# A change to a kernel

A Trainium2 kernel in raw Bass. Each change is traced through the code before it is run; then its result is given, and at the end why.

## The inputs

From the reference program:

~~~python
D_MODEL = 1024
BATCH = 1
SEQ = 1024
DEPTH = 1
DEC_BATCH = 8
DEC_SEQ = 1
PAST_LEN = 8192
PAGE_SIZE = 128
MIX_WIDTH = D_MODEL
LRU_WIDTH = (3 * MIX_WIDTH) // 8
LRU_HEADS = 6
LRU_HEAD_DIM = LRU_WIDTH // LRU_HEADS
CONV_WIDTH = 4
LRU_C = 8.0
MLSTM_WIDTH = (3 * MIX_WIDTH) // 8
MLSTM_HEADS = 4
MLSTM_HEAD_DIM = MLSTM_WIDTH // MLSTM_HEADS
MLSTM_CHUNK = 128
POOL_WIDTH = MIX_WIDTH - LRU_WIDTH - MLSTM_WIDTH
POOL_WINDOWS = (2, 4, 8, 16)
POOL_GROUPS = 4
POOL_GROUP_DIM = POOL_WIDTH // POOL_GROUPS
POOL_BUF = 15
D_FF = 4 * D_MODEL
EPS = 1e-6
IN_COLS = 2 * LRU_WIDTH + 4 * MLSTM_WIDTH + 2 * MLSTM_HEADS + POOL_WIDTH
kernel_name = "hybrid_rglru_mlstm_pool_decode_step"
~~~

The reference program's inputs, by name, type and shape:

~~~text
x_prompt: float32 [1, 1024, 1024]
x_sample: float32 [8, 1, 1024]
state_lru_h: float32 [1, 8, 384]
state_lru_conv: float32 [1, 8, 3, 384]
state_mlstm_C: float32 [1, 8, 4, 96, 96]
state_mlstm_n: float32 [1, 8, 4, 96]
state_mlstm_m: float32 [1, 8, 4]
state_pool: float32 [1, 8, 15, 256]
c_prompt: float32 [1, 1024]
c_sample: float32 [8, 1024]
norm1_g: float32 [1, 1024]
norm2_g: float32 [1, 1024]
w_ada: float32 [1, 1024, 6144]
b_ada: float32 [1, 6144]
w_in: float32 [1, 1024, 2568]
conv_w: float32 [1, 4, 384]
conv_b: float32 [1, 384]
lru_wa: float32 [1, 6, 64, 64]
lru_ba: float32 [1, 6, 64]
lru_wx: float32 [1, 6, 64, 64]
lru_bx: float32 [1, 6, 64]
lru_lam: float32 [1, 384]
mlstm_bi: float32 [1, 4]
mlstm_bf: float32 [1, 4]
mlstm_norm_g: float32 [1, 4, 96]
pool_w: float32 [1, 4, 64, 64]
pool_scale: float32 [1, 4, 64]
w_out: float32 [1, 1024, 1024]
w_ff1: float32 [1, 1024, 4096]
w_ff2: float32 [1, 4096, 1024]
final_g: float32 [1024]
~~~

## The kernel

This version passes the check below. Parts that the changes do not touch are left out, as marked.

~~~python
from contextlib import ExitStack
import numpy as np
import concourse.bass as bass
from concourse import mybir
ALU = mybir.AluOpType
ACT = mybir.ActivationFunctionType
AX_X = mybir.AxisListType.X
F32 = mybir.dt.float32
F32R = mybir.dt.float32r
P = 128
D = 1024
SEQ = 1024
DEC = 8
TOK = SEQ + DEC
CH = TOK // 3
NCH = 3
LAST = CH - DEC
KT = D // P
LRU_T = 3
ML_T = 3
POOL_T = 2
HEADS, HD = 4, 96
HV = HD + 1
CONV = 4
WINS = (2, 4, 8, 16)
HALVES = ((0, 64), (64, 128))
PBUF = 15
EPS = 1e-6
LC = 128
NLC = SEQ // LC
ROWS = HEADS * (NLC + 1)
VCOLS = HEADS * HD + 2 * HEADS
FF_BLOCKS = 4
NADA = 6 * KT
AH = KT // 2
NPAIR = NADA // 2
ADA_START = (0, 4, 1, 5, 2, 6, 3, 7)
ADA_FIRST = 2 * len(ADA_START)
N_MIX = 2 * LRU_T + 3 * ML_T + POOL_T
N_KQO = LRU_T + 3 * ML_T
N_OUT = KT
N_FF = FF_BLOCKS * 2 * KT
N_UNITS = N_MIX + N_OUT + N_FF
RAW = 4
FUS = 4
NEG_BIG = -3.0e38
_COLS = {}
# ... lines 48 to 53 left out
NCOLS = _at
UNIT_KIND = [("k", 0), ("k", 1)] + [("xr", t) for t in range(3)] + [("k", 2)] + [("q", t) for t in range(3)] + \
            [("o", t) for t in range(3)] + [("u", t) for t in range(2)] + [("gr", t) for t in range(3)]
KQO = ("k", "q", "o")
def unit_of(kind, t):
    return UNIT_KIND.index((kind, t))
# ... lines 60 to 68 left out
    def refill(key):
        return ("R", raw_at[key] + RAW)
# ... lines 71 to 89 left out
    after = {6: [("G1",)], 7: [("G2",)], 9: [("G3",)], 10: [("LRUC", 0)], 11: [("G4",)],
             12: [("LRUG", 0)], 13: [("LRUA", 0)], 14: [("LRUM", 0)], 15: [("LRUC", 1)],
             17: [("LRUG", 1)], 18: [("LRUA", 1)], 19: [("LRUM", 1)], 20: [("LRUC", 2)],
             22: [("LRUG", 2)], 23: [("LRUA", 2)], 24: [("LRUM", 2)], 25: [("SMA",)],
             26: [("TS",), ("LD", 0)]}
    o = 3 * N_KQO - 3 * ML_T
    for i, at in enumerate((1, 3, 5, 8, 10, 13, 16, 19)):
# ... lines 97 to 99 left out
    for at, steps in ((0, [("SMK",)]), (2, [("SMB", 0)]), (3, [("SMB", 1)]), (7, [("SMB", 2)]), (8, [("SMB", 3)]),
                      (9, [("LDO", 0)]), (10, [("SMC",), ("Y", 0)]), (12, [("Y", 1), ("POOLV", 0)]),
                      (14, [("YS",)]), (15, [("Y", 2), ("POOLV", 1)]), (16, [("Y", 3)]), (17, [("POOL", 0), ("POOLD",)]), (18, [("POOL", 1), ("Y", 4)]),
                      (19, [("Y", 5)]), (21, [("Y", 6)]), (22, [("Y", 7)])):
# ... lines 104 to 115 left out
AUX = ["X0", "X1", "X2", "X3", "X4"]
# ... lines 117 to 119 left out
    def add(key, bank):
        use[key] = (bank, count[bank])
        count[bank] += 1
# ... lines 123 to 157 left out
    def __init__(self, sem):
        self.sem, self.base, self.off = sem, 0, 0
    @property
    def at(self):
        return self.base + self.off
    def enter(self, i, per):
        self.before, self.per = self.at, per
        self.base, self.off = self.before + i * per, 0
    def leave(self, times):
        assert self.off == self.per, (self.off, self.per)
        self.base, self.off = self.before + times * self.per, 0
def norm_target(c, kt):
    return ("HS", 0, SEQ, DEC) if kt == KT else ("H", kt, c * CH, LAST if c == NCH - 1 else CH)
# ... lines 171 to 184 left out
def build(nc, I, O):
# ... lines 186 to 190 left out
    P_MIX = len(pieces)
    P_NORM = NCH * KT + 1
    P_FF = P_MIX + P_NORM
# ... lines 194 to 196 left out
    ADA_ORDER = [k[1] for k in raw_seq if k[0] == "ADA" and k[2] == 0]
    SHIFTED = KT - 2
    PER = NCH * RAW
    N_SQ = NCH * KT
    U_FF = N_MIX + N_OUT
    U_LAST = U_FF + (FF_BLOCKS - 1) * 2 * KT
    U_MID, P_MID = U_FF + 2 * KT, P_FF + NCH * KT
    P_LAST = P_FF + (FF_BLOCKS - 1) * NCH * KT
    N_LD_S = 1 + 4 + 2 * (4 + 1) + 1
    with ExitStack() as ctx:
        SLOT = TOK * 4
        top = [nc.sbuf_base + (-nc.sbuf_base) % 32]
        def region(size):
            a = top[0]
            top[0] += size + (-size) % 32
            return a
        def at(name, shape, off, dt=F32):
            return nc.alloc_sbuf_tensor_at(name, shape, dt, offset=off)
        def new(name, shape, dt=F32):
            return at(name, shape, region(int(np.prod(shape[1:])) * 4), dt)
        rH = top[0]
        H_hi = new("H_hi", [P, KT, TOK], F32R)
        H_lo = new("H_lo", [P, KT, TOK], F32R)
        rY = region(2 * KT * SLOT)
        Y_hi = at("Y_hi", [P, KT, TOK], rY, F32R)
        Y_lo = at("Y_lo", [P, KT, TOK], rY + KT * SLOT, F32R)
        RAWW = new("RAWW", [P, RAW, KT * P])
        W_hi = new("W_hi", [P, 2, KT * P], F32R)
        W_lo = new("W_lo", [P, 2, KT * P], F32R)
        rX = region(KT * SLOT)
        X = at("X", [P, KT, TOK], rX)
# ... lines 228 to 230 left out
        XR = [at(f"XR{t}", [P, SEQ + CONV - 1], slot[3 + t]) for t in range(3)]
        XC, RG = at("XC", [P, TOK], slot[6]), at("RG", [P, TOK], slot[7])
        IG, AG, TH = at("IG", [P, TOK], slot[11]), at("AG", [P, TOK], slot[12]), at("TH", [P, TOK], slot[13])
        BT, MU = at("BT", [P, TOK], slot[14]), at("MU", [P, TOK], slot[15])
        HS = [at(f"HS{t}", [P, TOK], slot[8 + t]) for t in range(3)]
        PA = [at(f"PA{j}", [P, TOK], slot[1 + j]) for j in range(2)]
        PB = [at(f"PB{j}", [P, TOK], slot[6 + j]) for j in range(2)]
        OUTN = at("OUTN", [P, KT, TOK], rY)
        WV_raw = at("WV_raw", [P, KT, VCOLS], rX)
        WV_lo = at("WV_lo", [P, KT, VCOLS], rX + KT * VCOLS * 4, F32R)
        VS = [at(f"VS{b}", [P, HEADS, HV], rX + 2 * KT * VCOLS * 4 + 1568 * b) for b in range(2)]
        inx_at = [rX]
        def inx(name, shape):
            a, size = inx_at[0], int(np.prod(shape[1:])) * 4
            inx_at[0] += size + (-size) % 32
            assert inx_at[0] <= rX + KT * SLOT, name
            return at(name, shape, a)
        K96 = [inx(f"K96_{b}", [HD, HEADS, LC]) for b in range(2)]
        Q96 = [inx(f"Q96_{b}", [HD, HEADS, LC]) for b in range(2)]
        VB = [inx(f"VB{b}", [P, HEADS, HV]) for b in range(2)]
        NM, EX = inx("NM", [P, HEADS, LC]), inx("EX", [P, HEADS, LC])
        KW, CN = inx("KW", [P, HEADS, HD]), inx("CN", [HD, HEADS, HV])
        T1, NUM = inx("T1", [P, HEADS, HV]), inx("NUM", [P, HEADS, HV])
        HM = [inx(f"HM{b}", [P, HEADS, HD]) for b in range(4)]
        OT = inx("OT", [P, ML_T, LC])
        FU = new("FU", [P, FUS, 3 * LC])
        ST = [new(f"ST{b}", [P, TOK]) for b in range(2)]
        rN = region(14 * LC * 4)
        SQ, SS = at("SQ", [P, 2, CH], rN), at("SS", [P, TOK], rN + 2 * CH * 4)
        GT = at("GT", [P, 2, CH], rN)
        CW = KT * (DEC + 1)
        MOD, CTX = new("MOD", [P, NADA, DEC + 1]), new("CTX", [P, CW + 32 - DEC - 1])
        CTS = at("CTS", [P, CW], rH)
        ADS = new("ADS", [P, 2 * P])
        COLS, IDN, ONE = new("COLS", [P, NCOLS]), new("IDN", [P, P]), new("ONE", [P, P])
        EPT, LS = new("EPT", [P, 1]), new("LS", [P, 6, LRU_T])
        XS, OUTC = new("XS", [P, LRU_T, DEC, CONV]), new("OUTC", [P, LRU_T, CONV - 1])
        OUTL = new("OUTL", [P, LRU_T, DEC + 1])
        SG = inx("SG", [P, 3 * ML_T, DEC])
        BDL = at("BDL", [P, 2 * LRU_T, P], slot[0])
        BDP = new("BDP", [P, POOL_T, P])
        UB, UO, UM = new("UB", [P, POOL_T, DEC, PBUF + 1]), new("UO", [P, POOL_T, PBUF]), new("UM", [P, DEC])
        MASK, T8 = inx("MASK", [P, LC]), new("T8", [P, DEC])
        GTE = inx("GTE", [P, 2 * HEADS, NLC + 1])
# ... lines 275 to 277 left out
        GR = at("GR", [ROWS, 14, LC], rN)
        R_I, R_F, R_T, R_U, R_LN, R_C, R_LF, R_BC, R_A, R_INT, R_M, R_NM, R_W, R_EM = range(14)
        GB, M0, SR = new("GB", [ROWS, 2]), new("M0", [ROWS, DEC]), new("SR", [ROWS, DEC, 4])
        MPC, BM, MP = new("MPC", [ROWS, 1]), new("BM", [1, 2 * ROWS]), new("MP", [1, ROWS])
        COL, DECB = inx("COL", [P, 4, ROWS]), inx("DECB", [HD, ROWS])
        SM4 = new("SM4", [P, 8, HEADS])
        VH = HD // 4
        CS, TC = at("CS", [P, VH, HD], slot[11]), at("TC", [P, VH // 4, HD], slot[11] + VH * HD * 4)
# ... lines 286 to 291 left out
        DB = [ctx.enter_context(nc.psum_tensor(f"D{c}", [P, 512], F32)) for c in range(NCH)]
        XB = {n: ctx.enter_context(nc.psum_tensor(n, [P, 512], F32)) for n in AUX}
        def dram(name, shape):
            return nc.dram_tensor(name, shape, F32).ap()
# ... lines 296 to 299 left out
        def col(name, k=0, n=1, p0=0, p1=P):
            a = _COLS[name][0] + k
            return COLS[p0:p1, a:a + n]
        def heads(ap):
            return ap.rearrange("p (h d) -> p h d", h=HEADS)
        def colh(k, c):
            return COL[:, k, :].rearrange("p (h c) -> p h c", c=NLC + 1)[:, :, c]
        def wide(ap, n):
            return ap.unsqueeze(2).to_broadcast([ap.shape[0], ap.shape[1], n])
        def over(ap, n):
            return ap.unsqueeze(1).to_broadcast([ap.shape[0], n, ap.shape[1]])
        def tile(t, i, a, b):
            if isinstance(i, int):
                return t[:, i, a:b]
            return t[:, bass.ds(i, 1), a:b].rearrange("p a n -> p (a n)")
        def sem(name):
            return ctx.enter_context(nc.semaphore(name))
        d_full = [sem(f"dense{c}_full") for c in range(NCH)]
        d_free = [sem(f"dense{c}_free") for c in range(NCH)]
        x_full = {b: sem(f"{b}_full") for b in AUX}
        x_free = {b: sem(f"{b}_free") for b in AUX}
        raw_in = [sem(f"raw{r}_in") for r in range(RAW)]
        w_hi_ready, w_lo_ready = sem("w_hi_ready"), sem("w_lo_ready")
        full_ready = sem("full_ready")
        hi_ready, lo_ready = sem("hi_ready"), sem("lo_ready")
        sq_ready, ss_done = sem("sq_ready"), sem("ss_done")
# ... lines 326 to 333 left out
        ld_xres = [sem(f"ld_xres{m}") for m in range(KT)]
# ... lines 335 to 354 left out
        fin_ready, out_done = sem("fin_ready"), sem("out_done")
        c_out, s_out = sem("c_out"), sem("s_out")
        def st_count(u, b):
            return sum(v % 2 == b and kind in KQO for v, (kind, _) in enumerate(UNIT_KIND[:u]))
        def raw_wait(e, key):
            n = raw_at[key]
            e.wait_ge(raw_in[n % RAW], 16 * (n // RAW + 1))
            return n % RAW
        def raw_slot(u):
            return raw_at[("W", u)] % RAW
        def load_raw(e, n):
            key = raw_seq[n]
            src = I["WADA"][2 * key[1] + key[2]] if key[0] == "ADA" else I["W"][key[1]]
            e.dma_start(RAWW[:, n % RAW, :], src).then_inc(raw_in[n % RAW], 16)
        def raw_used(e, n):
            key = raw_seq[n]
            if key[0] == "W":
                e.wait_ge(w_lo_ready, key[1] + 1)
            elif key[2]:
                wait_full(e, ("ADA", key[1]))
            else:
                e.wait_ge(ada_half, ADA_ORDER.index(key[1]) + 1)
        def mod_ready(e):
            b, n = use[("ADT", NPAIR - 1)]
            e.wait_ge(x_free[b], n + 1)
        def bank(key):
            return XB[use[key][0]]
        def wait_full(e, key):
            b, n = use[key]
            e.wait_ge(x_full[b], n + 1)
        def free(key):
            return x_free[use[key][0]]
        block = ctx.enter_context(nc.Block())
        @block.sync
        def _(sp):
            x_v = I["x"].rearrange("(k p) t -> p k t", p=P)
            def load_x(c):
                sp.dma_start(X0T[:, :, c * CH:(c + 1) * CH], x_v[:, :, c * CH:(c + 1) * CH]).then_inc(ld_x[c], 16)
            def load_o(c):
                sp.dma_start(OT[:], o_d.rearrange("(j p) t -> p j t", p=P)[:, :, c * LC:(c + 1) * LC]).then_inc(ld_o, 16)
# ... lines 395 to 409 left out
            for s in plan:
# ... lines 411 to 462 left out
                elif k == "SMA":
# ... lines 464 to 467 left out
                    sp.dma_start(sr_d.rearrange("b h k -> h b k"), SR[NLC::NLC + 1, :, :]).then_inc(sr_stored, 16)
                    sp.dma_start(O["m_s"], SR[:]).then_inc(out_done, 16)
                    sp.wait_ge(sr_stored, 16)
                    rows = sr_d.rearrange("b h k -> (b h) k")
# ... lines 472 to 501 left out
            def load_residual(m):
                sp.dma_start(X[:, m, :], I["x"][m * P:(m + 1) * P, :]).then_inc(ld_xres[m], 16)
            wait_full(sp, ("A", NLC - 1))
            wait_full(sp, ("U", NLC - 1))
# ... lines 506 to 512 left out
            for m in range(4, KT):
                load_residual(m)
            sp.dma_start(O["m_p"], MP[:]).then_inc(out_done, 16)
            sp.wait_ge(h_ready, LRU_T)
            sp.dma_start(O["lru"], OUTL[:]).then_inc(out_done, 16)
            sp.dma_start(O["conv_p"], OUTC[:]).then_inc(out_done, 16)
            sp.dma_start(O["conv_s"], XS[:]).then_inc(out_done, 16)
            sp.wait_ge(u_small, POOL_T)
            sp.dma_start(O["pool_p"], UO[:]).then_inc(out_done, 16)
            sp.dma_start(O["pool_s"], UB[:]).then_inc(out_done, 16)
            with sp.Fori(0, (N_OUT + N_FF - RAW) // RAW) as g:
                for j in range(RAW):
                    r = (N_MIX + NADA + j) % RAW
                    sp.wait_ge(w_lo_ready, g * RAW + (N_MIX + j + 1))
                    sp.dma_start(RAWW[:, r, :], I["W"][bass.ds(g * RAW + (N_MIX + RAW + j), 1)].rearrange("a p n -> p (a n)")
                                 ).then_inc(raw_in[r], 16)
            sp.wait_ge(w_lo_ready, N_UNITS - RAW + 1)
            sp.dma_start(RAWW[:, (N_UNITS + NADA) % RAW, :], I["W"][N_UNITS - 1]).then_inc(raw_in[(N_UNITS + NADA) % RAW], 16)
            y_v = O["y"].rearrange("(k p) t -> p k t", p=P)
            for c in range(NCH):
                for kt in range(KT):
                    sp.wait_ge(fin_ready, c * KT + kt + 1)
                    sp.dma_start(y_v[:, kt, c * CH:(c + 1) * CH], OUTN[:, kt, c * CH:(c + 1) * CH]).then_inc(out_done, 16)
            sp.wait_ge(s_out, 32)
            sp.wait_ge(out_done, 16 * (7 + NCH * KT))
        def piece_views(where, f):
            kind, kt, t0, n = where
            hi, lo = (Y_hi, Y_lo) if kind in ("Y", "Y3") else (H_hi, H_lo)
            if kind in ("Y3", "HS"):
                w = ML_T if kind == "Y3" else KT
                return hi[:, kt:kt + w, t0:t0 + n], lo[:, kt:kt + w, t0:t0 + n], \
                    FU[:, f, 0:w * n].rearrange("p (j t) -> p j t", j=w)
            return hi[:, kt, t0:t0 + n], lo[:, kt, t0:t0 + n], FU[:, f, 0:n]
        def views(key):
            return piece_views(target[key], full_at[key] % FUS)
        def norm_pieces(c):
            return range(KT + 1 if c == NCH - 1 else KT)
        def norm2_piece(c, kt):
            n = P_MIX + c * KT + kt
            return n, *piece_views(norm_target(c, kt), n % FUS)
        def norm_done(c):
            return (c + 1) * KT + (c == NCH - 1)
        def u_unit(j):
            return N_MIX - LRU_T - POOL_T + j
        def pool_windows(e, j, link):
            U, A, B = ST[u_unit(j) % 2], PA[j], PB[j]
            def doubled(dst, src, by, p0):
                link(e.tensor_tensor(dst[p0:P, by:SEQ], src[p0:P, by:SEQ], src[p0:P, 0:SEQ - by], ALU.add))
                link(e.tensor_copy(dst[p0:P, 0:by], src[p0:P, 0:by]))
# ... lines 562 to 569 left out
            for (p0, p1), src in zip(HALVES, (A, B)):
                link(e.tensor_tensor(src[p0:p1, 0:PBUF], src[p0:p1, 0:PBUF], col("fix", j * PBUF, PBUF, p0, p1), ALU.mult))
        def steps_of(paired=None):
            out = []
            for p in range(2):
                if p == paired:
                    out += [(2 * p + k % 2, k // 2, k % 3, 2 * p + k // 3) for k in range(6)]
                else:
                    out += [(j, c, c, j) for j in (2 * p, 2 * p + 1) for c in range(NCH)]
            return out
        def next_parts(paired):
            out = {}
            for p in range(2):
                if p or paired != 0:
                    out[6 * p] = (2 * p + 1, NCH - 1, 2 * p - 1)
                out[6 * p + 5 if p == paired else 6 * p + 3] = (2 * p + 2, 1 if p == paired else NCH - 1, 2 * p + (p == paired))
            return out
        WOVEN = ([], [], [], range(0, 3), range(3, 6), range(6, KT))
        FF_SLOT = [(P_FF + q) % FUS for q in range(PER)]
        @block.gpsimd
        def _(pool):
            def w_lo(u, raw, s):
                pool.wait_ge(w_hi_ready, u + 1)
                nc.gpsimd.tensor_tensor(W_lo[:, s, :], RAWW[:, raw, :], W_hi[:, s, :].bitcast(F32),
                                        ALU.subtract).then_inc(w_lo_ready, 1)
            def lo(n, hi_v, lo_v, fu_v):
                pool.wait_ge(hi_ready, n + 1)
                nc.gpsimd.tensor_tensor(lo_v, fu_v, hi_v.bitcast(F32), ALU.subtract).then_inc(lo_ready, 1)
            steps = Rise(pool_step)
            def link(ins):
                steps.off += 1
                ins.then_inc(pool_step, 1)
                pool.wait_ge(pool_step, steps.at)
            def add_square(n, c, s):
                pool.wait_ge(sq_ready, n + (N_SQ + 1))
                nc.gpsimd.tensor_tensor(SS[:, c * CH:(c + 1) * CH], SS[:, c * CH:(c + 1) * CH], SQ[:, s, :],
                                        ALU.add).then_inc(ss_done, 1)
                pool.wait_ge(ss_done, n + 1)
            nc.gpsimd.memset(SS[:], 0.0).then_inc(ss_zero, 1)
            for s in plan:
# ... lines 610 to 617 left out
                elif k in ("Y", "YS"):
                    if k == "Y" and s[1] == 0:
                        pool.wait_ge(s_out, 32)
                    lo(full_at[s], *views(s))
                elif k == "POOL":
                    for c in range(NCH):
                        lo(full_at[(*s, c)], *views((*s, c)))
                elif s == ("POOLV", 0):
                    pool.wait_ge(h_ready, LRU_T)
                    for c in range(NCH):
                        pool.wait_ge(d_free[c], u_unit(0) + 1)
                    pool_windows(nc.gpsimd, 0, link)
                    pool.wait_ge(u_kept, 1)
                    U = ST[u_unit(0) % 2]
                    for e, ((p0, p1), src) in enumerate(zip(HALVES, (PA[0], PB[0]))):
                        link(nc.gpsimd.tensor_scalar(src[p0:p1, 0:SEQ], src[p0:p1, 0:SEQ], col("inv_win", 0, 1, p0, p1), None, ALU.mult))
                        nc.gpsimd.tensor_tensor(U[p0:p1, 0:SEQ], src[p0:p1, 0:SEQ], U[p0:p1, 0:SEQ], ALU.subtract).then_inc(u_diff, 1)
                        pool.wait_ge(u_diff, e + 1)
            def clear():
                nc.gpsimd.memset(SS[:], 0.0).then_inc(ss_zero, 1)
            def units(first, g, hidden=None, piece=None, square=None, paired=None, between=None):
                parts = next_parts(paired)
                for q, (j, c, _, _) in enumerate(steps_of(paired)):
                    if q in parts:
                        v = parts[q][0]
                        w_lo(g * RAW + (first + v), (first + v + NADA) % RAW, (first + v) % 2)
                    if hidden is not None:
                        f = hidden * RAW + j
                        lo(piece + q, tile(Y_hi, f, c * CH, (c + 1) * CH),
                           tile(Y_lo, f, c * CH, (c + 1) * CH), FU[:, FF_SLOT[q], 0:CH])
                    if square is not None:
                        add_square(square + q, c, q % 2)
                    if between is not None and q >= 6:
                        between(q - 6)
            clear()
            pool.wait_ge(ss_zero, 2)
            units(N_MIX, 0, square=0)
            def lows(c, kts):
                for kt in kts:
                    lo(*norm2_piece(c, kt))
            units(N_MIX, 1, square=PER, paired=1, between=lambda k: lows(0, WOVEN[k]))
            w_lo(U_FF + 1, (U_FF + 1 + NADA) % RAW, (U_FF + 1) % 2)
            for c in range(1, NCH):
                lows(c, norm_pieces(c))
            clear()
            pool.wait_ge(ss_zero, 3)
            for g in range(KT // RAW):
                units(U_FF, g, hidden=g, piece=g * PER + P_FF, paired=0 if g == 0 else None)
# ... lines 666 to 677 left out
        def _(act):
            step = Rise(act_step)
            def link(ins):
                step.off += 1
                ins.then_inc(act_step, 1)
                act.wait_ge(act_step, step.at)
            def w_hi(u, raw, s, landed, bank=NCH - 1, uses=None):
                act.wait_ge(raw_in[raw], landed)
                if not (isinstance(u, int) and u < 2):
                    act.wait_ge(d_full[bank], u - 1 if uses is None else uses)
                nc.scalar.activation(W_hi[:, s, :], RAWW[:, raw, :], ACT.Copy).then_inc(w_hi_ready, 1)
            def hi(n, hi_v, fu_v):
                act.wait_ge(full_ready, n + 1)
                nc.scalar.activation(hi_v, fu_v, ACT.Copy).then_inc(hi_ready, 1)
            def hi_key(key):
                h, _, f = views(key)
                hi(full_at[key], h, f)
            def hi_norm(n, hi_v, lo_v, fu_v, shift, kt):
                if kt >= SHIFTED:
                    hi(n, hi_v, fu_v)
                else:
                    act.wait_ge(full_ready, n + 1)
                    nc.scalar.activation(hi_v, fu_v, ACT.Identity, bias=MOD[:, shift + kt, 0:1])
                    nc.scalar.activation(fu_v, fu_v, ACT.Identity, bias=MOD[:, shift + kt, 0:1]).then_inc(hi_ready, 1)
            def root(norm, c):
                wait_full(act, norm)
                nc.scalar.activation(SS[:, c * CH:(c + 1) * CH], bank(norm)[:, 0:CH], ACT.Sqrt, bias=EPT[:], scale=1.0 / D
                                     ).then_inc(free(norm), 1)
            act.wait_ge(ld_c, 16)
            nc.scalar.activation(CTS[:], CTX[:, 0:CW], ACT.Sigmoid).then_inc(sig_c, 1)
# ... lines 708 to 713 left out
            for s in plan:
# ... lines 715 to 742 left out
                elif k == "D":
# ... lines 744 to 766 left out
                    else:
                        q = NCH * t + c
                        back = [("D", N_MIX - LRU_T + (q - 2) // NCH, (q - 2) % NCH)] if q >= 2 else [("N", NCH - 1, KT)]
                        act.wait_ge(full_ready, full_at[back[0]] + 1)
                        nc.scalar.activation(GT[:, q % 2, :], src, ACT.Gelu_apprx_tanh).then_inc(d_free[c], 1)
                        hi_key(s)
                elif k == "LRUG":
# ... lines 774 to 823 left out
            def units(first, g, hidden=None, piece=None, square=None, paired=None, between=None):
                parts = next_parts(paired)
                for q, (j, c, bank, v) in enumerate(steps_of(paired)):
                    if q in parts:
                        w, last, use_of = parts[q]
                        w_hi(g * RAW + (first + w), (first + w + NADA) % RAW, (first + w) % 2,
                             g * 16 + 16 * ((first + w + NADA) // RAW + 1), last, g * RAW + (first + use_of + 1))
                    n = g * RAW + (first + v + 1)
                    if hidden is not None:
                        act.wait_ge(d_full[bank], n)
                        act.wait_ge(full_ready, piece + (q - 1))
                        nc.scalar.activation(GT[:, q % 2, :], DB[bank][:, 0:CH], ACT.Relu).then_inc(d_free[bank], 1)
                        hi(piece + q, tile(Y_hi, hidden * RAW + j, c * CH, (c + 1) * CH), FU[:, FF_SLOT[q], 0:CH])
                    if square is not None:
                        act.wait_ge(d_free[bank], n)
                        if square + q >= 2:
                            act.wait_ge(ss_done, square + (q - 1))
                        nc.scalar.activation(SQ[:, q % 2, :], tile(X, g * RAW + j, c * CH, (c + 1) * CH), ACT.Square).then_inc(sq_ready, 1)
                    if between is not None and q >= 6:
                        between(q - 6)
            units(N_MIX, 0, square=0)
            mod_ready(act)
            def roots(n, k):
                for c in {2: (0,), 4: (1,), 5: (2,)}.get(k, ()):
                    root(("NORM", n, c), c)
            def highs(c, kts):
                for kt in kts:
                    hi_norm(*norm2_piece(c, kt), 3 * KT, kt)
            def after_out(k):
                if k < 5:
                    roots(2, k)
                highs(0, WOVEN[k])
            units(N_MIX, 1, square=PER, paired=1, between=after_out)
            u = U_FF + 1
            w_hi(u, (u + NADA) % RAW, u % 2, 16 * ((u + NADA) // RAW + 1))
            root(("NORM", 2, 2), 2)
            for c in range(1, NCH):
                highs(c, norm_pieces(c))
            for g in range(KT // RAW):
                units(U_FF, g, hidden=g, piece=g * PER + P_FF, paired=0 if g == 0 else None)
            with act.Fori(0, KT // RAW) as g:
# ... lines 865 to 875 left out
        def _(dve):
            step = Rise(dve_step)
            V = nc.vector
            def link(ins):
                step.off += 1
                ins.then_inc(dve_step, 1)
                dve.wait_ge(dve_step, step.at)
            def tell(ins, s, n):
                ins.then_inc(s, 1)
                dve.wait_ge(s, n)
            def slot_free(n):
                if not (isinstance(n, int) and n < FUS):
                    dve.wait_ge(lo_ready, n - (FUS - 1))
                return (n % FUS) if isinstance(n, int) else None
            def put_free(ins, key):
                tell(ins, free(key), use[key][1] + 1)
# ... lines 892 to 898 left out
            def modulation(key):
                j, (bk, n) = 2 * key[1], use[key]
                wait_full(dve, key)
                ps = XB[bk][:, 0:32].rearrange("p (e b) -> p e b", e=2)[:, :, 0:DEC + 1]
                put_free(V.tensor_tensor(MOD[:, j:j + 2, :], ps, wide(col("b_ada", j, 2), DEC + 1), ALU.add), key)
                if j // KT in (1, 4):
                    link(V.scalar_tensor_tensor(out=MOD[:, j:j + 2, :], in0=MOD[:, j:j + 2, :], scalar=1.0,
                                                in1=wide(col("g1" if j < 2 * KT else "g2", j % KT, 2), DEC + 1), op0=ALU.add, op1=ALU.mult))
            def normed(x, c, kt, n, shift, scale):
                f = slot_free(n)
                if kt < KT:
                    _, _, a, w = norm_target(c, kt)
                    one = V.scalar_tensor_tensor(out=FU[:, f, 0:w], in0=x[:, kt, a:a + w], scalar=MOD[:, scale + kt, 0:1],
                                                 in1=SS[:, a:a + w], op0=ALU.mult, op1=ALU.mult)
                    if kt >= SHIFTED:
                        link(one)
                        one = V.tensor_scalar(FU[:, f, 0:w], FU[:, f, 0:w], MOD[:, shift + kt, 0:1], None, ALU.add)
                    one.then_inc(full_ready, 1)
                else:
                    v = FU[:, f, 0:KT * DEC].rearrange("p (k b) -> p k b", k=KT)
                    link(V.tensor_tensor(v, x[:, :, SEQ:], over(SS[:, SEQ:], KT), ALU.mult))
                    link(V.tensor_tensor(v, v, MOD[:, scale:scale + KT, 1:], ALU.mult))
                    V.tensor_tensor(v, v, MOD[:, shift:shift + KT, 1:], ALU.add).then_inc(full_ready, 1)
            def inverse_root(norm, c):
                b, n = use[norm]
                dve.wait_ge(x_free[b], n + 1)
                link(V.reciprocal(SS[:, c * CH:(c + 1) * CH], SS[:, c * CH:(c + 1) * CH]))
# ... lines 926 to 937 left out
            for s in plan:
# ... lines 939 to 1057 left out
                    put_free(V.tensor_tensor(KW[:], heads(bank(("KT", c))[:, 0:HEADS * HD]), wide(colh(1, c), HD), ALU.mult), ("KT", c))
# ... lines 1059 to 1061 left out
                elif k == "AB":
                    c = s[1]
                    A, B = ("A", c), ("B", c)
# ... lines 1065 to 1101 left out
                elif k == "POOLV":
# ... lines 1103 to 1106 left out
                    U = ST[u % 2]
# ... lines 1108 to 1119 left out
                elif k == "POOLD":
                    U = ST[u_unit(1) % 2]
# ... lines 1122 to 1138 left out
                elif k == "SMB":
# ... lines 1140 to 1147 left out
                    VQ = VH // 4
# ... lines 1149 to 1166 left out
                    dve.wait_ge(smc_root, 1)
                    link(V.reciprocal(D32[:, 6:7], D32[:, 5:6]))
                    tell(V.tensor_scalar(H32[:], H32[:], D32[:, 6:7], None, ALU.mult), smc_y, 1)
            def units(first, g, residual=None, hidden=None, piece=None, paired=None, between=None):
                for q, (j, c, bank, v) in enumerate(steps_of(paired)):
                    a, n = c * CH, g * RAW + (first + v + 1)
                    if hidden is not None:
                        dve.wait_ge(d_free[bank], n)
                        slot_free(piece + q)
                        V.tensor_tensor(FU[:, FF_SLOT[q], 0:CH], GT[:, q % 2, :], GT[:, q % 2, :], ALU.mult).then_inc(full_ready, 1)
                        continue
                    gate, tiles = residual
                    m_x, m_g = tiles * RAW + j, tiles * RAW + (gate + j)
                    dve.wait_ge(d_full[bank], n)
                    w = CH
                    if c == NCH - 1:
                        w = LAST
                        link(V.tensor_tensor(T8[:], DB[bank][:, LAST:CH], tile(MOD, m_g, 1, DEC + 1), ALU.mult))
                        link(V.tensor_tensor(tile(X, m_x, SEQ, TOK), tile(X, m_x, SEQ, TOK), T8[:], ALU.add))
                    tell(V.scalar_tensor_tensor(out=tile(X, m_x, a, a + w), in0=DB[bank][:, 0:w], scalar=tile(MOD, m_g, 0, 1),
                                                in1=tile(X, m_x, a, a + w), op0=ALU.mult, op1=ALU.add), d_free[bank], n)
                    if between is not None and q >= 6:
                        between(q - 6)
            mod_ready(dve)
            def pieces2(c, kts):
                for kt in kts:
                    normed(X, c, kt, P_MIX + c * KT + kt, 3 * KT, 4 * KT)
            def after_out(k):
                if k == 2:
                    inverse_root(("NORM", 2, 0), 0)
                pieces2(0, WOVEN[k])
            for g in range(N_OUT // RAW):
                for m in range(g * RAW, (g + 1) * RAW):
                    dve.wait_ge(ld_xres[m], 16)
                units(N_MIX, g, residual=(2 * KT, g), paired=1 if g else None, between=after_out if g else None)
            for c in range(1, NCH):
                inverse_root(("NORM", 2, c), c)
                pieces2(c, norm_pieces(c))
# ... lines 1205 to 1221 left out
            units(U_LAST + KT, 0, residual=(5 * KT, 0))
            def final(c, kts):
                for kt in kts:
                    a, b = c * CH, (c + 1) * CH
                    V.scalar_tensor_tensor(out=OUTN[:, kt, a:b], in0=X[:, kt, a:b], scalar=col("gf", kt), in1=SS[:, a:b],
                                           op0=ALU.mult, op1=ALU.mult).then_inc(fin_ready, 1)
            def after_last(k):
                if k == 2:
                    inverse_root(("NORM", 3, 0), 0)
                final(0, WOVEN[k])
# ... lines 1232 to 1236 left out
        def _(pe):
            T = nc.tensor
            def take(key):
                b, n = use[key]
                if n:
                    pe.wait_ge(x_free[b], n)
                return XB[b]
            def done(ins, key):
                ins.then_inc(x_full[use[key][0]], 1)
            def ada(i, half):
                raw = raw_wait(pe, ("ADA", i, half))
                ps = take(("ADA", i)) if half == 0 else bank(("ADA", i))
                for j in range(AH):
                    k = (AH * half + j) * (DEC + 1)
                    one = T.matmul(ps[32 * j:32 * j + 32, 0:2 * P], CTX[:, k:k + 32], RAWW[:, raw, j * 2 * P:(j + 1) * 2 * P],
                                   start=(half == 0), stop=(half == 1), tile_position=(0, 32 * j))
                if half:
                    done(one, ("ADA", i))
                else:
                    one.then_inc(ada_half, 1)
            def ada_turn(key):
                bk, n = use[("ADA", key[1])]
                pe.wait_ge(x_free[bk], n + 1)
                ps = take(key)
                for e in range(2):
                    one = T.matmul(ps[:, 16 * e:16 * e + DEC + 1], ADS[:, e * P:(e + 1) * P], col("sel", 0, DEC + 1), start=True, stop=True)
                done(one, key)
            def sum_squares(key, c, added, upto):
                pe.wait_ge(added, upto)
                ps = take(key)
                done(T.matmul(ps[:, 0:CH], ONE[:], SS[:, c * CH:(c + 1) * CH], start=True, stop=True), key)
            def dense(s, c, hi, lo, bank):
                for kt in range(KT):
                    w_h, w_l = W_hi[:, s, kt * P:(kt + 1) * P], W_lo[:, s, kt * P:(kt + 1) * P]
                    a, b = c * CH, (c + 1) * CH
                    T.matmul(DB[bank][:, 0:CH], w_h, hi[:, kt, a:b], start=(kt == 0), stop=False)
                    T.matmul(DB[bank][:, 0:CH], w_h, lo[:, kt, a:b], start=False, stop=False)
                    one = T.matmul(DB[bank][:, 0:CH], w_l, hi[:, kt, a:b], start=False, stop=(kt == KT - 1))
                one.then_inc(d_full[bank], 1)
# ... lines 1276 to 1400 left out
                    for c in range(NCH):
                        key = (*s, c)
                        done(T.matmul(take(key)[:, 0:CH], BDP[:, j, :], ST[u % 2][:, c * CH:(c + 1) * CH], start=True, stop=True), key)
            def units(first, g, hi, lo, ready, paired=False, norm=None):
                for k in range(2 * NCH):
                    j, c, bank, v = (k % 2, k // 2, k % 3, k // 3) if paired else (k // 3, k % 3, k % 3, k // 3)
                    if k == 0 or k == (1 if paired else NCH):
                        pe.wait_ge(w_lo_ready, g * 2 + (first + j + 1))
                    pe.wait_ge(lo_ready, ready(c))
                    pe.wait_ge(d_free[bank], g * 2 + (first + v))
                    dense((first + j) % 2, c, hi, lo, bank)
                    if norm is not None and k in (2, 4, 5):
                        n, base = norm
                        done_c = (2, 4, 5).index(k)
                        sum_squares(("NORM", n, done_c), done_c, ss_done, base + NCH * (KT - 2) + 2 * (done_c + 1))
            def ff1(b, u, pairs):
                with pe.Fori(*pairs) as g:
                    units(u, b * KT + g, H_hi, H_lo, lambda c: P_MIX + norm_done(c))
            def ff2(b, u, p, pairs):
                with pe.Fori(*pairs) as g:
                    units(u, b * KT + g, Y_hi, Y_lo, lambda c: b * (2 * PER) + (p + NCH * (KT - 1) + c + 1))
            with pe.Fori(0, N_OUT // 2 - 1) as g:
                units(N_MIX, g, Y_hi, Y_lo, lambda c: P_MIX)
            units(N_MIX, N_OUT // 2 - 1, Y_hi, Y_lo, lambda c: P_MIX, paired=True, norm=(2, 0))
            units(U_FF, 0, H_hi, H_lo, lambda c: P_MIX + norm_done(c), paired=True)
            ff1(0, U_FF, (1, KT // 2))
            ff2(0, U_FF + KT, P_FF, (0, KT // 2))
            with pe.Fori(0, FF_BLOCKS - 2) as b:
                ff1(b, U_MID, (0, KT // 2))
                ff2(b, U_MID + KT, P_MID, (0, KT // 2))
            ff1(0, U_LAST, (0, KT // 2))
            ff2(0, U_LAST + KT, P_LAST, (0, KT // 2 - 1))
            units(U_LAST + KT, KT // 2 - 1, Y_hi, Y_lo, lambda c: P_LAST + NCH * (KT - 1) + c + 1, paired=True, norm=(3, N_SQ))
def kernel(**inputs):
    import concourse.bacc as bacc
    from concourse.bass_utils import run_bass_kernel_spmd
    a = {k: np.ascontiguousarray(v) for k, v in inputs.items()}
    f32 = np.float32
    def units(w):
        k, n = w.shape
        return w.reshape(k // P, P, n // P, P).transpose(2, 1, 0, 3).reshape(n // P, P, (k // P) * P)
    def tiles(v):
        return v.reshape(-1, P).T
    w_in = a["w_in"][0]
# ... lines 1445 to 1452 left out
    W = np.concatenate([np.stack([cut_units[kind][t] for kind, t in UNIT_KIND]), units(a["w_out"][0])] + mlp)
# ... lines 1454 to 1461 left out
    sel = np.tile(np.eye(32, DEC + 1, dtype=f32), (P // 32, 1))
# ... lines 1463 to 1497 left out
    I = {n[3:]: nc.dram_tensor(n, v.shape, mybir.dt.from_np(v.dtype), kind="ExternalInput").ap() for n, v in arrays.items()}
    O = {n: nc.dram_tensor(f"out_{n}", s, F32, kind="ExternalOutput").ap() for n, s in outs.items()}
# ... lines 1500 to 1515 left out
~~~

## The check

Each version is built for the chip and then run in the instruction-level simulator with its race detector on. The run must end, and the outputs must be finite and agree with the reference within bounds. A version can fail by a data race, a semaphore race, a deadlock, NaN or inf, wrong values, a read of memory that it has not written, or a refusal by the build. The simulator fills memory that was never written with NaN and refuses most reads of bytes that still belong to an earlier tile. The race detector takes semaphore waits and drains, with what follows from them, as order. Queue order serves between TensorE's matmuls and transposes, except in the row-tile case below; on another engine it does not order a compute instruction's write after an earlier compute instruction's read, whatever the distance. It also counts as data races, when nothing orders them, two engines on one PSUM bank and 32-partition quadrant, reads included; two matmuls from different row tiles of one tiling mode into one bank and quadrant; and two Pool instructions in which different Q7 cores both read or both write the same 16 partitions, the cores being counted from each operand's start partition. A wait on an engine's compute instruction covers its earlier compute instructions. Most reads of SBUF or PSUM bytes last written under another tensor's name are refused, padding included.

## Change 1, to the kernel above

~~~diff
--- before.py
+++ after.py
@@ -40,7 +40,8 @@
 N_KQO = LRU_T + 3 * ML_T
 N_OUT = KT
 N_FF = FF_BLOCKS * 2 * KT
-N_UNITS = N_MIX + N_OUT + N_FF
+OUT_USES = 2 * KT
+N_UNITS = N_MIX + OUT_USES + N_FF
 RAW = 4
 FUS = 4
 NEG_BIG = -3.0e38
@@ -198,7 +199,10 @@
     SHIFTED = KT - 2
     PER = NCH * RAW
     N_SQ = NCH * KT
-    U_FF = N_MIX + N_OUT
+    U_FF = N_MIX + OUT_USES
+    SKEW = OUT_USES - N_OUT
+    OUT_STEPS = [(m, 0, m) for m in range(KT)] + [(KT + m, c, m) for m in range(KT) for c in (1, 2)]
+    OUT_LAST = {v: k for k, (v, _, _) in enumerate(OUT_STEPS)}
     U_LAST = U_FF + (FF_BLOCKS - 1) * 2 * KT
     U_MID, P_MID = U_FF + 2 * KT, P_FF + NCH * KT
     P_LAST = P_FF + (FF_BLOCKS - 1) * NCH * KT
@@ -520,14 +524,18 @@
             sp.wait_ge(u_small, POOL_T)
             sp.dma_start(O["pool_p"], UO[:]).then_inc(out_done, 16)
             sp.dma_start(O["pool_s"], UB[:]).then_inc(out_done, 16)
-            with sp.Fori(0, (N_OUT + N_FF - RAW) // RAW) as g:
+            for u in range(N_MIX + RAW, U_FF + RAW):
+                r = (u + NADA) % RAW
+                sp.wait_ge(w_lo_ready, u - RAW + 1)
+                sp.dma_start(RAWW[:, r, :], I["W"][N_MIX + (u - N_MIX) % KT if u < U_FF else u - SKEW]).then_inc(raw_in[r], 16)
+            with sp.Fori(0, N_FF // RAW - 1) as g:
                 for j in range(RAW):
-                    r = (N_MIX + NADA + j) % RAW
-                    sp.wait_ge(w_lo_ready, g * RAW + (N_MIX + j + 1))
-                    sp.dma_start(RAWW[:, r, :], I["W"][bass.ds(g * RAW + (N_MIX + RAW + j), 1)].rearrange("a p n -> p (a n)")
+                    r = (U_FF + NADA + j) % RAW
+                    sp.wait_ge(w_lo_ready, g * RAW + (U_FF + j + 1))
+                    sp.dma_start(RAWW[:, r, :], I["W"][bass.ds(g * RAW + (U_FF - SKEW + RAW + j), 1)].rearrange("a p n -> p (a n)")
                                  ).then_inc(raw_in[r], 16)
             sp.wait_ge(w_lo_ready, N_UNITS - RAW + 1)
-            sp.dma_start(RAWW[:, (N_UNITS + NADA) % RAW, :], I["W"][N_UNITS - 1]).then_inc(raw_in[(N_UNITS + NADA) % RAW], 16)
+            sp.dma_start(RAWW[:, (N_UNITS + NADA) % RAW, :], I["W"][N_UNITS - SKEW - 1]).then_inc(raw_in[(N_UNITS + NADA) % RAW], 16)
             y_v = O["y"].rearrange("(k p) t -> p k t", p=P)
             for c in range(NCH):
                 for kt in range(KT):
@@ -585,6 +593,7 @@
                 out[6 * p + 5 if p == paired else 6 * p + 3] = (2 * p + 2, 1 if p == paired else NCH - 1, 2 * p + (p == paired))
             return out
         WOVEN = ([], [], [], range(0, 3), range(3, 6), range(6, KT))
+        OUT_NORM = {KT + 3 + i: range(i, i + 1) for i in range(KT)}
         FF_SLOT = [(P_FF + q) % FUS for q in range(PER)]
         @block.gpsimd
         def _(pool):
@@ -651,11 +660,18 @@
                         between(q - 6)
             clear()
             pool.wait_ge(ss_zero, 2)
-            units(N_MIX, 0, square=0)
             def lows(c, kts):
                 for kt in kts:
                     lo(*norm2_piece(c, kt))
-            units(N_MIX, 1, square=PER, paired=1, between=lambda k: lows(0, WOVEN[k]))
+            for k, (v, c, m) in enumerate(OUT_STEPS):
+                u = N_MIX + v + 1
+                if k == KT:
+                    pool.wait_ge(w_lo_ready, u)
+                if k >= KT and c == 1:
+                    w_lo(u, (u + NADA) % RAW, u % 2)
+                add_square(k, c, k % 2)
+                if k in OUT_NORM:
+                    lows(0, OUT_NORM[k])
             w_lo(U_FF + 1, (U_FF + 1 + NADA) % RAW, (U_FF + 1) % 2)
             for c in range(1, NCH):
                 lows(c, norm_pieces(c))
@@ -827,8 +843,8 @@
                     if q in parts:
                         w, last, use_of = parts[q]
                         w_hi(g * RAW + (first + w), (first + w + NADA) % RAW, (first + w) % 2,
-                             g * 16 + 16 * ((first + w + NADA) // RAW + 1), last, g * RAW + (first + use_of + 1))
-                    n = g * RAW + (first + v + 1)
+                             g * 16 + 16 * ((first + w + NADA) // RAW + 1), last, g * RAW + (first - SKEW + use_of + 1))
+                    n = g * RAW + (first - SKEW + v + 1)
                     if hidden is not None:
                         act.wait_ge(d_full[bank], n)
                         act.wait_ge(full_ready, piece + (q - 1))
@@ -841,24 +857,36 @@
                         nc.scalar.activation(SQ[:, q % 2, :], tile(X, g * RAW + j, c * CH, (c + 1) * CH), ACT.Square).then_inc(sq_ready, 1)
                     if between is not None and q >= 6:
                         between(q - 6)
-            units(N_MIX, 0, square=0)
-            mod_ready(act)
+            def out_done(v):
+                k = OUT_LAST[v]
+                return k % NCH, N_MIX + k // NCH + 1
+            def highs(c, kts):
+                for kt in kts:
+                    hi_norm(*norm2_piece(c, kt), 3 * KT, kt)
+            def weights(u):
+                v = u - N_MIX - 2
+                w_hi(u, (u + NADA) % RAW, u % 2, 16 * ((u + NADA) // RAW + 1),
+                     *(out_done(v) if v >= 0 else (NCH - 1, u - 1)))
+            for k, (v, c, m) in enumerate(OUT_STEPS):
+                if c <= 1:
+                    weights(N_MIX + v + 1)
+                act.wait_ge(d_free[k % NCH], N_MIX + k // NCH + 1)
+                if k >= 2:
+                    act.wait_ge(ss_done, k - 1)
+                nc.scalar.activation(SQ[:, k % 2, :], X[:, m, c * CH:(c + 1) * CH], ACT.Square).then_inc(sq_ready, 1)
+                if k == KT:
+                    mod_ready(act)
+                    root(("NORM", 2, 0), 0)
+                if k in OUT_NORM:
+                    highs(0, OUT_NORM[k])
+            root(("NORM", 2, 1), 1)
+            weights(U_FF + 1)
+            highs(1, norm_pieces(1))
+            root(("NORM", 2, 2), 2)
+            highs(2, norm_pieces(2))
             def roots(n, k):
                 for c in {2: (0,), 4: (1,), 5: (2,)}.get(k, ()):
                     root(("NORM", n, c), c)
-            def highs(c, kts):
-                for kt in kts:
-                    hi_norm(*norm2_piece(c, kt), 3 * KT, kt)
-            def after_out(k):
-                if k < 5:
-                    roots(2, k)
-                highs(0, WOVEN[k])
-            units(N_MIX, 1, square=PER, paired=1, between=after_out)
-            u = U_FF + 1
-            w_hi(u, (u + NADA) % RAW, u % 2, 16 * ((u + NADA) // RAW + 1))
-            root(("NORM", 2, 2), 2)
-            for c in range(1, NCH):
-                highs(c, norm_pieces(c))
             for g in range(KT // RAW):
                 units(U_FF, g, hidden=g, piece=g * PER + P_FF, paired=0 if g == 0 else None)
             with act.Fori(0, KT // RAW) as g:
@@ -1167,38 +1195,43 @@
                     dve.wait_ge(smc_root, 1)
                     link(V.reciprocal(D32[:, 6:7], D32[:, 5:6]))
                     tell(V.tensor_scalar(H32[:], H32[:], D32[:, 6:7], None, ALU.mult), smc_y, 1)
+            def add_residual(c, bank, n, m_x, m_g):
+                a, w = c * CH, CH
+                dve.wait_ge(d_full[bank], n)
+                if c == NCH - 1:
+                    w = LAST
+                    link(V.tensor_tensor(T8[:], DB[bank][:, LAST:CH], tile(MOD, m_g, 1, DEC + 1), ALU.mult))
+                    link(V.tensor_tensor(tile(X, m_x, SEQ, TOK), tile(X, m_x, SEQ, TOK), T8[:], ALU.add))
+                tell(V.scalar_tensor_tensor(out=tile(X, m_x, a, a + w), in0=DB[bank][:, 0:w], scalar=tile(MOD, m_g, 0, 1),
+                                            in1=tile(X, m_x, a, a + w), op0=ALU.mult, op1=ALU.add), d_free[bank], n)
             def units(first, g, residual=None, hidden=None, piece=None, paired=None, between=None):
                 for q, (j, c, bank, v) in enumerate(steps_of(paired)):
-                    a, n = c * CH, g * RAW + (first + v + 1)
+                    a, n = c * CH, g * RAW + (first - SKEW + v + 1)
                     if hidden is not None:
                         dve.wait_ge(d_free[bank], n)
                         slot_free(piece + q)
                         V.tensor_tensor(FU[:, FF_SLOT[q], 0:CH], GT[:, q % 2, :], GT[:, q % 2, :], ALU.mult).then_inc(full_ready, 1)
                         continue
                     gate, tiles = residual
-                    m_x, m_g = tiles * RAW + j, tiles * RAW + (gate + j)
-                    dve.wait_ge(d_full[bank], n)
-                    w = CH
-                    if c == NCH - 1:
-                        w = LAST
-                        link(V.tensor_tensor(T8[:], DB[bank][:, LAST:CH], tile(MOD, m_g, 1, DEC + 1), ALU.mult))
-                        link(V.tensor_tensor(tile(X, m_x, SEQ, TOK), tile(X, m_x, SEQ, TOK), T8[:], ALU.add))
-                    tell(V.scalar_tensor_tensor(out=tile(X, m_x, a, a + w), in0=DB[bank][:, 0:w], scalar=tile(MOD, m_g, 0, 1),
-                                                in1=tile(X, m_x, a, a + w), op0=ALU.mult, op1=ALU.add), d_free[bank], n)
+                    add_residual(c, bank, n, tiles * RAW + j, tiles * RAW + (gate + j))
                     if between is not None and q >= 6:
                         between(q - 6)
             mod_ready(dve)
             def pieces2(c, kts):
                 for kt in kts:
                     normed(X, c, kt, P_MIX + c * KT + kt, 3 * KT, 4 * KT)
-            def after_out(k):
-                if k == 2:
+            for k, (v, c, m) in enumerate(OUT_STEPS):
+                if k < KT:
+                    u = N_MIX + v + 1
+                    dve.wait_ge(w_hi_ready, u + 1)
+                    V.tensor_tensor(W_lo[:, u % 2, :], RAWW[:, (u + NADA) % RAW, :], W_hi[:, u % 2, :].bitcast(F32),
+                                    ALU.subtract).then_inc(w_lo_ready, 1)
+                    dve.wait_ge(ld_xres[m], 16)
+                add_residual(c, k % NCH, N_MIX + k // NCH + 1, m, 2 * KT + m)
+                if k == KT + 1:
                     inverse_root(("NORM", 2, 0), 0)
-                pieces2(0, WOVEN[k])
-            for g in range(N_OUT // RAW):
-                for m in range(g * RAW, (g + 1) * RAW):
-                    dve.wait_ge(ld_xres[m], 16)
-                units(N_MIX, g, residual=(2 * KT, g), paired=1 if g else None, between=after_out if g else None)
+                if k in OUT_NORM:
+                    pieces2(0, OUT_NORM[k])
             for c in range(1, NCH):
                 inverse_root(("NORM", 2, c), c)
                 pieces2(c, norm_pieces(c))
@@ -1401,17 +1434,20 @@
                     for c in range(NCH):
                         key = (*s, c)
                         done(T.matmul(take(key)[:, 0:CH], BDP[:, j, :], ST[u % 2][:, c * CH:(c + 1) * CH], start=True, stop=True), key)
-            def units(first, g, hi, lo, ready, paired=False, norm=None):
+            def units(first, g, hi, lo, ready, paired=False, norm=None, norm_late=None):
                 for k in range(2 * NCH):
                     j, c, bank, v = (k % 2, k // 2, k % 3, k // 3) if paired else (k // 3, k % 3, k % 3, k // 3)
                     if k == 0 or k == (1 if paired else NCH):
                         pe.wait_ge(w_lo_ready, g * 2 + (first + j + 1))
                     pe.wait_ge(lo_ready, ready(c))
-                    pe.wait_ge(d_free[bank], g * 2 + (first + v))
+                    pe.wait_ge(d_free[bank], g * 2 + (first - SKEW + v))
                     dense((first + j) % 2, c, hi, lo, bank)
-                    if norm is not None and k in (2, 4, 5):
-                        n, base = norm
-                        done_c = (2, 4, 5).index(k)
+                    if norm_late is not None and k == 0:
+                        key, late_c, upto = norm_late
+                        sum_squares(key, late_c, ss_done, upto)
+                    if norm is not None and k in norm[2]:
+                        n, base, at = norm
+                        done_c = at.index(k)
                         sum_squares(("NORM", n, done_c), done_c, ss_done, base + NCH * (KT - 2) + 2 * (done_c + 1))
             def ff1(b, u, pairs):
                 with pe.Fori(*pairs) as g:
@@ -1419,10 +1455,17 @@
             def ff2(b, u, p, pairs):
                 with pe.Fori(*pairs) as g:
                     units(u, b * KT + g, Y_hi, Y_lo, lambda c: b * (2 * PER) + (p + NCH * (KT - 1) + c + 1))
-            with pe.Fori(0, N_OUT // 2 - 1) as g:
-                units(N_MIX, g, Y_hi, Y_lo, lambda c: P_MIX)
-            units(N_MIX, N_OUT // 2 - 1, Y_hi, Y_lo, lambda c: P_MIX, paired=True, norm=(2, 0))
-            units(U_FF, 0, H_hi, H_lo, lambda c: P_MIX + norm_done(c), paired=True)
+            for k, (v, c, m) in enumerate(OUT_STEPS):
+                u = N_MIX + v
+                if c <= 1:
+                    pe.wait_ge(w_lo_ready, u + 1)
+                pe.wait_ge(lo_ready, P_MIX)
+                pe.wait_ge(d_free[k % NCH], N_MIX + k // NCH)
+                dense(u % 2, c, Y_hi, Y_lo, k % NCH)
+                if k == KT + 1:
+                    sum_squares(("NORM", 2, 0), 0, ss_done, KT)
+            sum_squares(("NORM", 2, 1), 1, ss_done, NCH * KT - 1)
+            units(U_FF, 0, H_hi, H_lo, lambda c: P_MIX + norm_done(c), paired=True, norm_late=(("NORM", 2, 2), 2, NCH * KT))
             ff1(0, U_FF, (1, KT // 2))
             ff2(0, U_FF + KT, P_FF, (0, KT // 2))
             with pe.Fori(0, FF_BLOCKS - 2) as b:
@@ -1430,7 +1473,7 @@
                 ff2(b, U_MID + KT, P_MID, (0, KT // 2))
             ff1(0, U_LAST, (0, KT // 2))
             ff2(0, U_LAST + KT, P_LAST, (0, KT // 2 - 1))
-            units(U_LAST + KT, KT // 2 - 1, Y_hi, Y_lo, lambda c: P_LAST + NCH * (KT - 1) + c + 1, paired=True, norm=(3, N_SQ))
+            units(U_LAST + KT, KT // 2 - 1, Y_hi, Y_lo, lambda c: P_LAST + NCH * (KT - 1) + c + 1, paired=True, norm=(3, N_SQ, (2, 4, 5)))
 def kernel(**inputs):
     import concourse.bacc as bacc
     from concourse.bass_utils import run_bass_kernel_spmd
~~~

### Trace

1. The hunks in order.
 - Constants: `OUT_USES` = 16, `N_UNITS` = 17+16+64 = 97 (N_MIX = 6+9+2 = 17).
 - `U_FF` = 33, `SKEW` = 8, `OUT_STEPS` has 24 entries, `OUT_LAST` maps a use to its last step.
 - sync: 16 static raw loads, a shorter Fori, a shifted DRAM index.
 - `OUT_NORM`: steps 11..18 carry norm pieces kt 0..7.
 - gpsimd: W_lo for uses from step 8, squares, lows.
 - act: `units` skewed; W_hi, squares, roots and highs recast.
 - dve: `add_residual`, W_lo for the first eight uses, pieces.
 - pe: skew in `units`, `norm_late`, new out loop.

2. Raw ring on sync. NADA = 48, so slot r = (u+48)%4 = u%4. The static loop covers u = 21..36. Each waits `w_lo_ready` >= u-3, meaning unit u-4 is consumed. For u < 33 the row is 17+(u-17)%8: u=21 gives 21, u=25 gives 17, u=32 gives 24. For u=33..36 the row is 25..28. Fori has 64//4-1 = 15 trips; g=0, j=0 loads unit 37 from row 33-8+4 = 29 into slot 33%4 = 1 = 37%4, after `w_lo_ready` >= 34. Last g=14, j=3: unit 96, row 88. That is already the last unit (N_UNITS-1 = 96, row 88).

3. The old count: N_OUT+N_FF-RAW = 68, 17 trips, units 21..88, with N_UNITS 89; the last unit there was 88. The old trailing load took I["W"][88] into slot (89+48)%4 = 1, a unit 89 that is one past the end, loaded because `units` prefetches `first + v` with v up to 4. Now it waits `w_lo_ready` >= 94 and loads row 97-8-1 = 88 into slot 97%4 = 1. Unit 93 sat in slot 1 and its w_lo count is 94. It matches in kind.

4. `raw_in` counts. Act waits 16*((u+48)//4+1). For u=18: 16*17 on slot 2, and load number 66 is the 17th on slot 2. Static loads continue that numbering. The ADA pieces interleave in `raw_seq`; the total of W units loaded through 20 plus 96 ADA halves is what sets the offset. `NADA` = 48 pieces of half-unit? `I["WADA"][2*key[1]+key[2]]` with NPAIR = 24 gives 48. So 48+21 loads precede, n = u+48. Consistent.

5. Dense bank counts. Before out, each `d_full`/`d_free` stands at 17 (one per mixer unit per bank). Out step k uses bank k%3 and waits `d_free` >= 17+k//3; 24 steps raise each bank to 25. FF unit 33 then waits 33-8+v = 25+v. `units` in act: n = first-8+v+1 = 26 for v=0. For `paired`, bank k%3, v=k//3 suits. The w_hi last argument is first-8+use_of+1. All dense waits in the remaining Fori lines that are left out call `units` with `g`, presumably; those lines are partly unseen. `first` U_LAST = 33+48 = 81 and U_MID = 49, parity odd as before: before U_FF was 25, odd. Slot (first+j)%2 is unchanged.

6. Weight slots W_hi/W_lo, two deep. Unit u = 17+v uses slot u%2. PE at step k with c <= 1 waits `w_lo_ready` >= u+1: k=0 needs 18, k=8 (v=8, c=1) needs 26, k=9 (c=2) reuses. Who produces unit 17 itself? Formerly `units(N_MIX, 0)` asked at q = 0 for `parts[0]` = use 2*0+1 = v 1, i.e. unit 18; unit 17 came from the mixer plan. The same here: step 0 makes unit 18. Last step (v=15, c=1, k=22) makes unit 33; `weights(U_FF+1)` makes unit 34.

7. Guard on overwriting W_hi. `weights(u)` with v = u-19. Step 0: u=18, v=-1, so it waits `d_full[2]` >= 17. Unit 16 is the previous user of slot 0, whose last dense is bank 2, count 17. Step 1: u=19, v=0, OUT_LAST 0 = 0, bank 0, count 18. Step 7: u=24, v=5... in fact u=17+7+1 = 25, v=6, k=6, bank 0, count 20. Step 8: v=8, u=26, out_done(7): k=7, bank 1, count 20. Step 10: v=9, u=27, out_done(8): last k=9, bank 0, count 21. Step 22: u=33, out_done(14): k = 21, bank 0, count 25. `weights(34)`: v=15, k=23, bank 2, count 25. Each names the dense that last read the slot. W_lo of that slot was also read by that dense, and W_lo follows W_hi, so it is covered.

8. W_hi reading RAWW and W_lo: DVE computes W_lo for u=18..25 (k<8), after `w_hi_ready` >= u+1. Pool then starts at u=26 (k=8). Pool at k=8 has u = 17+8+1 = 26 and waits `w_lo_ready` >= 26, which is the DVE's unit 25 increment, so increments from two engines are ordered. Is the Pool's earlier mixer increment ordered before the DVE's first? DVE waits `w_hi_ready` >= 19; Act issues W_hi 18 after `d_full[2]` >= 17, which PE sends after unit 16 and its `w_lo_ready` wait. Unit 17's W_lo on Pool (increment 18) is not in that chain. DVE unit 18 increments to a count of 18 or 19 while Pool's unit 17 may still be pending.

9. Question: can a DVE W_lo(18) increment precede Pool's W_lo(17)? DVE waits `w_hi_ready` >= 19 only. Pool's W_lo(17) sits in the plan or left-out lines; after it Pool runs `lo` pieces, `clear()`, `pool.wait_ge(ss_zero, 2)`. Does DVE reach step 0 after something that follows Pool's W_lo(17)? `mod_ready(dve)` waits on an ADT bank release, a DVE event. DVE's SMC and mLSTM pieces wait on other engines. In the plan, Y steps follow; DVE writes FU after `slot_free(n)`, that is `lo_ready` >= n-3. The last Y and POOL pieces come late. DVE issues full pieces up to P_MIX-1 and for that waits `lo_ready` >= P_MIX-4, a Pool event. Pool is in order and a wait on one of its instructions covers earlier ones, so if W_lo(17) precedes piece P_MIX-4 on Pool, the order stands.

10. Where W_lo(17) lies in Pool's order. The plan gives units with one-ahead weights: Pool's W_lo(17) belongs with the last mixer unit's plan step, and the second table runs 0..22 after some base. The tail `("POOL", 1), ("Y", 4)`, `Y 5..7` come at 18..22 there; the lines are partly left out (plan_mix). With seven or so pieces among Y 5, 6, 7 at the end, W_lo(17), needed for prefetch during the last mixer unit, most likely precedes. The printed lines leave the exact placing open, but DVE's `slot_free` supplies a Pool wait late.

11. The other direction: sync waits on `w_lo_ready` u-3 for u=21 need 18. With Pool's 17 ordered before DVE's 18, the count 18 is met by Pool alone. In the loop, waits from 19 to 26 are met by DVE; 27 on by Pool. Pool's 27th increment is ordered after its wait for 26. DVE W_lo itself: operands SBUF, F32R output, start partition 0, legal on VectorE. DVE's read of RAWW follows `w_hi_ready`, whose Act instruction waited on `raw_in`, so the landing is inherited.

12. Act, DVE and PE circularity. At step 0, Act makes W_hi 18, then waits `d_free[0]` >= 18. DVE waits `w_hi_ready` >= 19, makes W_lo 18, then adds the residual. Step k=1: Act W_hi 19 waits `d_full[0]` >= 18, met. At k=8 Act makes W_hi 26 after `d_full[1]` >= 20 and waits `d_free[2]` >= 19; DVE needs `d_full[2]` >= 20 for step 8 bank 2, n = 17+2+1 = 20, Act likewise waits 20. PE needs `w_lo_ready` >= 26, DVE's. At k=9 Act has no weights. Closed so far.

13. SQ and SS. Act's SQ slot k%2 waits `ss_done` >= k-1, Pool's add of square k-2. Pool waits `sq_ready` >= k+25. `ss_zero` >= 2 precedes. NORM 2,0: after steps 0..7 all c=0 squares are in, so PE waits `ss_done` >= 8 at k=9, writes the AUX bank; Act `root` at k=8 waits for it. At that point Act has issued W_hi up to 26, and square 8. PE step 9 needs W unit 25 only, `d_free[0]` >= 20 (step 6, done), lo. So PE reaches sum_squares; Act continues. `root` writes SS[:, 0:344]; Pool adds into other columns only. DVE at k=9 `inverse_root` waits `x_free`. PE step 10 needs W 26, made by Pool at k=8 from W_hi 26: present.

14. Norm pieces at k=11..18. DVE normed(X, 0, kt=k-11) reads SS after the reciprocal and writes FU. For kt < 6 (`SHIFTED`) Act adds the shift. `slot_free` n-3: P_MIX+kt; Pool lows at k=11.. follow Act's highs. Pool order at k: w_lo, add_square(k), low. Act: weights, square k, high. DVE: residual k, piece. At k=11 Act waits `d_free[2]` >= 21 then high. No engine waits for a later step. Slot reuse for piece 4 at DVE k=15 needs low of piece 0, Pool at k=11. Fine. H_hi chunk 0 is written while PE reads Y_hi; separate region rH, and CTS/left-out H users end earlier. X m is written by add_residual and read by normed for c=0 columns, different columns of X from c=1,2 additions.

15. The rest of the norm. PE after the loop waits `ss_done` >= 23 for NORM 2,1. c=1 squares are at k=8,10,...,22, the last being k=22, count 23: right. NORM 2,2 needs 24, inside `norm_late` at k=0 of U_FF. FF unit 33 step 0 needs `w_lo_ready` >= 34 (Pool k=22), lo for chunk 0 (P_MIX+8, Pool k=18), `d_free[0]` >= 25. Act `root(2,1)`, weights(34), highs(1): needs DVE `inverse_root(1)` and pieces. Pool w_lo(34) precedes lows(1); Act's W_hi(34) waits `d_full[2]` >= 25 (step 23). Then root(2,2) waits PE k=0. PE k=0 done before k=1's need of W 34. Act highs(1) needs DVE pieces 8..15, and DVE needs x_free of root 1, done. DVE piece n needs lows n-3. No cycle.

16. AUX bank order: `use` counts from bank_uses (left out) assign NORM 2,0..2,2 in a fixed order; each waits `x_free` of its bank's previous use. In program order PE uses 2,0 then 2,1 then 2,2 as before, and the releases are by Act roots in that order. The hidden use of SS `clear()` on Pool follows lows(2), whose chain runs through DVE pieces' SS reads. Held.

17. Name and residual checks. Inside the act block `out_done` is defined as a function, a local to `_(act)`; it shadows the semaphore `out_done`. If the act function uses the semaphore elsewhere (for example an activation or DMA with `.then_inc(out_done, 16)` in left-out lines), it would become a local unbound before assignment and the build would stop. Printed act lines use no such semaphore. The sync count expects 16*(7+24); printed sync DMAs to it are m_s, m_p, lru, conv_p, conv_s, pool_p, pool_s = 7, plus 24 for y. So none comes from act, and the shadowing is harmless. `units` in act no longer receives `square` in the printed calls.

18. X timing: `ld_xres[m]` waited on DVE at k=m before the first touch; Act's X read at step k follows `d_free`, and the columns c=1,2 follow. All m are waited by k=7. X aliases WV_raw and the `inx` tensors, and RAWW is separate. DVE's c=2 writes at T8 are linked. MOD m_g = 16+m as int slices, as `tile` handles ints. d_free waits by DVE (`tell`) use n equal to PE count.

19. Weighing: counts, slots, banks and orders agree on all printed lines. The riskiest new access is DVE's W_lo(18) with its increment of `w_lo_ready` beside Pool's mixer increments; it is closed by DVE's `slot_free` wait on `lo_ready` P_MIX-4 if Pool's unit 17 precedes, and by `pool.wait_ge(w_lo_ready, u)` on the way back. The forecast is a pass, with the hand-over as the main risk.

Verdict before the run: it passes the check (chance of passing: 70 in 100).

### Result

The version failed with a semaphore race.

~~~text
SemaphoreRace: PE (I-7577) waits for semaphore $121 w_lo_ready >= 18, which can be met by Pool (I-688) (incremented it to 18) and also by DVE (I-4142) (incremented it to 19): on hardware the wait may pass after either.
~~~

## Trying a fix

Step 8 found it: the Pool increment to 18 is unit 17, the DVE increment to 19 is unit 18, and PE's wait for 18 is unit 17's. Step 9's `slot_free` does not order them. DVE must wait for Pool's count, as Pool waits at `k == KT`.

~~~diff
--- before.py
+++ after.py
@@ -1224,4 +1224,5 @@
                 if k < KT:
                     u = N_MIX + v + 1
+                    dve.wait_ge(w_lo_ready, u)
                     dve.wait_ge(w_hi_ready, u + 1)
                     V.tensor_tensor(W_lo[:, u % 2, :], RAWW[:, (u + NADA) % RAW, :], W_hi[:, u % 2, :].bitcast(F32),
~~~

At k = 0 the new wait is for 18, so DVE's increment to 19 follows the increments that PE's wait counts. At k = 1 to 7 it names DVE's own previous increment, so it adds no cycle. Pool's unit 17 comes before its output loop and needs no DVE output step. The return hand-over at 26 is already guarded. The remaining risk is a second fault in the new norm order or in left-out users of the skewed counts. Chance of passing: 80 in 100.

The patched version passed the check.

The run confirms that the hand-over to DVE was the fault and that the norm order behind it passes; the patched version was not run on a chip. The patch cures it with real order. Only the wait at `k == 0` is needed: later, the `tell` that ends `add_residual` has already waited on a DVE instruction that follows the previous W_lo, which covers it. Nothing of the change is given up. That Pool's unit 17 "needs no DVE output step" rested partly on left-out lines, but the run ended.

## Why change 1 failed

For a wait for at least a count, an increment that it did not count, and by which it can also be met, is safe only when ordered after the wait or after the increments that it counted. DVE's first increment was ordered after neither. Before the change the printed out-phase increments all came from Pool, in its own order.

On a chip (not run) it would likely harm when Pool lags: sync's wait for 18 could refill RAWW slot 1 while Pool reads unit 17. The Trainium skill's architecture overview says engines synchronise only through semaphores.

The trace in hindsight. Step 8 posed the right question. Step 10 dismissed it with "most likely precedes", step 11 then relied on "With Pool's 17 ordered before DVE's 18", and step 19 called the access closed on the unproved condition "if Pool's unit 17 precedes". The assumed cover was `slot_free`, which for the last mixer piece waits `lo_ready` >= P_MIX-4. That leaves the last four pieces uncovered, and nothing shown placed Pool's unit 17 before the covered ones. Step 9's condition is also one piece too weak: counted from 0, as its own P_MIX-1 is, the last covered piece is P_MIX-5, so preceding piece P_MIX-4 would not suffice.

The failing version's printed out loop has no DVE wait on `w_lo_ready`, although the same diff gives Pool `pool.wait_ge(w_lo_ready, u)` at `k == KT` for the hand-over back. That asymmetry was visible before the run; the patched version removes it.

Smaller slips: step 1 gives DVE W_lo "for the first eight uses", but by step 8's own range it makes units 18 to 25, and the first use, unit 17, stays with Pool. Step 4's "96 ADA halves" should be 48, two halves for each of NPAIR = 24. Step 10's "seven or so pieces among Y 5, 6, 7" should be three, because Pool's printed `Y` branch calls `lo` once for each step. Step 12's first figure for `d_free[2]` at k = 8 should be 20, as it says next.

To carry over. When a change hands a counting semaphore's increments from one engine to another, look, in each direction, for an order that puts the new engine's increments after the old engine's last one, or after the waits that the old engine's counts are to meet. A wait by the new engine on the old engine's last count gives that order. A chain through other semaphores gives it too, but only when every link is shown, not when it is merely probable.
